# A change to a kernel

A Trainium2 kernel in raw Bass. Each change is traced through the code before it is run; then its result is given, and at the end why.

## The inputs

From the reference program:

~~~python
D_MODEL = 1024
BATCH = 1
SEQ = 256
DEPTH = 1
D_MIX = D_MODEL
ATTN_WIDTH = D_MIX // 2
N_DIFF_HEADS = 4
DIFF_HEAD_DIM = ATTN_WIDTH // (2 * N_DIFF_HEADS)
DIFF_V_DIM = 2 * DIFF_HEAD_DIM
ATTN_QK = N_DIFF_HEADS * 2 * DIFF_HEAD_DIM
POOL_WIDTH = D_MIX - ATTN_WIDTH
POOL_WINDOWS = (2, 4, 8, 16)
N_POOL_GROUPS = len(POOL_WINDOWS)
POOL_GROUP_DIM = POOL_WIDTH // N_POOL_GROUPS
D_IN_PROJ = 2 * ATTN_QK + ATTN_WIDTH + POOL_WIDTH
ROPE_THETA = 500000.0
ROPE_DIM = DIFF_HEAD_DIM // 4
Q_BLOCK = 128
N_EXPERTS = 32
TOP_K = 4
D_EXPERT = D_MODEL
SWIGLU_LIMIT = 7.0
SWIGLU_ALPHA = 1.702
MOE_BLOCK = 128
PLE_DIM = 256
EPS = 1e-6
N_Q_HEADS = 8
N_KV_HEADS = 2
GROUP = N_Q_HEADS // N_KV_HEADS
HEAD_DIM = 64
ROT_DIM = HEAD_DIM // 4
WINDOW = 128
ATTN_BLOCK = 128
ATTN_WIDTH_2 = N_Q_HEADS * HEAD_DIM
KV_WIDTH = N_KV_HEADS * HEAD_DIM
HGRN_HEADS = 4
HGRN_KEY_DIM = 128
HGRN_VAL_DIM = 128
HGRN_KEY_WIDTH = HGRN_HEADS * HGRN_KEY_DIM
HGRN_WIDTH = HGRN_HEADS * HGRN_VAL_DIM
def setup_inputs(seed=0):
    out = dict(first_inputs(seed))
    for name, value in second_inputs(seed + 1).items():
        if name != "x":
            out[name + "_2"] = value
    return out
def setup_inputs(seed=0):
    import zlib
    import numpy as np
    out = dict(_drawn_inputs(seed))
    spreads = {}
    factors = {'lam_k2': 5.372,
     'b_gate': 3.732,
     'b_up': 8.0,
     'b_down': 6.212,
     'ple_gate_norm': 6.747,
     'ple_post_norm': 5.24,
     'norm1_w_2': 4.134,
     'q_norm_w_2': 8.0,
     'k_norm_w_2': 7.299,
     'attn_sinks_2': 200.0,
     'hgrn_lower_bounds_2': 2.836,
     'hgrn_norm_w_2': 20.326,
     'b_router_group_2': 64.0,
     'b_router_expert_2': 64.0,
     'norm2_w_2': 8.0,
     'w_router_group_2': 3.638,
     'w_router_expert_2': 3.527,
     'w_gate_experts_2': 3.305,
     'w_up_experts_2': 3.115,
     'w_down_experts_2': 3.111}
    for name, (base, spread) in spreads.items():
        noise = np.random.default_rng([zlib.crc32(name.encode()), seed]).standard_normal(out[name].shape)
        drawn = base * np.exp(spread * noise) if base else spread * noise
        out[name] = __import__('jax').numpy.asarray(drawn.astype(out[name].dtype))
    for name, factor in factors.items():
        out[name] = (out[name] * factor).astype(out[name].dtype)
    return out
~~~

## The kernel

This version passes the check below. Parts that the changes do not touch are left out, as marked.

~~~python
import math
from contextlib import ExitStack
import numpy as np
import concourse.bass as bass
from concourse import mybir
from concourse.bass import ds
F32 = mybir.dt.float32
I32 = mybir.dt.int32
BF16 = mybir.dt.bfloat16
ALU = mybir.AluOpType
ACT = mybir.ActivationFunctionType
X = mybir.AxisListType.X
P = 128
T = 256
TT = T // P
D = 1024
DC = D // P
EPS = 1e-6
NEG = -1.0e30
E = 32
CAP, CAP2 = 64, 32
CAPS = (CAP, CAP2)
ROUNDS = (T // CAP, T // CAP2)
NLIST = 16
SLOTS = 6
# ... lines 26 to 28 left out
LEVELS = 7
LAMBDA_INIT = 0.8 - 0.6 * math.exp(-0.3 * 0)
# ... lines 31 to 37 stand in the diff
    sems = {}
    def sem(name):
        if name not in sems:
            sems[name] = ctx.enter_context(nc.semaphore(name))
        return sems[name]
    def sb(name, shape, dt=F32):
        return ctx.enter_context(nc.sbuf_tensor(name, shape, dt))
    with ctx:
        ring = sb("ring", [P, SLOTS, SLOT])
        h = sb("h", [P, TT, D])
        xs = sb("xs", [P, TT, D])
        xT = sb("xT", [P, DC, T])
        Z = sb("Z", [P, TT, 4864])
        scr = sb("scr", [P, 9216])
        ps = ctx.enter_context(nc.psum_tensor("ps", [P, 8, 512], F32))
        ident = sb("ident", [P, P])
        zeros = sb("zeros", [P, P])
        ones = sb("ones", [P, P])
        mask_own = sb("mask_own", [P, 2 * P])
        mask_win = sb("mask_win", [P, 2 * P])
        tri = sb("tri", [P, P])
        pair = sb("pair", [P, LEVELS - 1, P // 2])
        iota = sb("iota", [P, CAP])
        sel = sb("sel", [P, E + 1])
        pcol = sb("pcol", [P, 1])
        thr = sb("thr", [P, sum(ROUNDS) - 2])
        gcol = sb("gcol", [P, 5, DC])
# ... lines 65 to 78 left out
        sinks = sb("sinks", [P, 8])
        lbc = sb("lbc", [P, 2, 4])
# ... lines 81 to 87 stand in the diff
        qss, qms, qrt, qrs = (st[:, 8 + 32 * k:40 + 32 * k] for k in range(4))
        lam = st[:, 136:144]
# ... lines 90 to 100 left out
        bias_gu = Z[:, 0, 0:512]
# ... lines 102 to 106 left out
        part = scr[:, 2048:2304]
        STRIPS = (4, 2)
# ... lines 109 to 112 left out
        msk, gat, eqs, pre = (moe[:, 360 + 64 * k:424 + 64 * k].rearrange("p (a e) -> p a e", a=TT) for k in range(4))
        rank = moe[:, 616:1128].rearrange("p (a r) -> p a r", a=TT)
        top = moe[:, 1128:1144].rearrange("p (a k) -> p a k", a=TT)
        few = moe[:, 1144:1256]
        one_hot = moe[:, 1256:1384].rearrange("p (a s) -> p a s", a=TT)
        gated = moe[:, 1384:1640].rearrange("p (a n) -> p a n", a=TT)
        back = moe[:, 1640:1896]
        picked = moe[:, 1896:2408]
        hid = moe[:, 2408:2920]
        y = moe[:, 2920:3432]
# ... lines 123 to 128 stand in the diff
        PARTS = (K, Q, U, V)
        PART_LO = {Q: 0, K: 512, V: 1024, U: 1536}
        front = [cols("w_in", PART_LO[part], 512) for part in PARTS]
        front += [(w["w_out"][0].rearrange("(c p) n -> p c n", p=P)[:, :, 512 * k:512 * (k + 1)], DC, 512) for k in range(2)]
        def slot(s, c, n):
            return ring[:, s, 0:c * n].rearrange("p (c n) -> p c n", c=c)
        W2 = "w_in_2"
        def chunks(name, lo, n):
            return w[name][0].rearrange("(c p) n -> p c n", p=P)[:, :, lo:lo + n], DC, n
        middle = [(chunks("w_ple_gate", 0, 512), 3), (chunks("w_ple_gate", 512, 512), 4),
                  (chunks(W2, 0, 512), 6), (chunks(W2, 512, 256), 8), (chunks(W2, 768, 512), 10),
                  (chunks(W2, 1280, 512), 12), (chunks(W2, 1792, 512), 14), (chunks(W2, 2304, 512), 16),
                  (chunks(W2, 2816, 512), 18), (chunks(W2, 3328, 512), 20), (chunks(W2, 3840, 512), 22),
# ... lines 142 to 147 stand in the diff
        HC = (4, 2)
        GATES = ("w_gate", "w_gate_experts_2")
        UPS = ("w_up", "w_up_experts_2")
        DOWNS = ("w_down", "w_down_experts_2")
        PER = (6, 3)
        TOPK = (4, 2)
        NR = (32, 36)
        def expert_loads(k, e, s0):
            def src(name, text, **sizes):
# ... lines 157 to 174 left out
        PAIR = (1, 2)
        NEXT = (["one_hot", "one_hot", "bias", "picked"], ["one_hot", "one_hot", "picked"])
        OWN = (["gated", "gated", "gate_min", "clip", "prod", "hidden", "hid"], ["gated", "gated", "prod", "hidden"])
        AHEAD = ("one_hot", "picked", "rows", "gathered", "turned")
# ... lines 179 to 186 left out
        def done_by(q, who, step):
            return sem(f"m_{who}_{step}" if q[0] == "m" else q + who)
        def after(eng, k, q, who, step, p):
            eng.wait_ge(done_by(q, who, step), count(k, q, who, step, p))
        def stage(eng, k, q, n, s0, name):
            s = s0 + LAST[k][name]
            if q[0] == "m":
                eng.wait_ge(free[s], n + 1 + FREE0[k][s])
            else:
                eng.wait_ge(sem(f"over_free{k}_{s}"), n + 1)
# ... lines 197 to 220 left out
        totals, at = [fg], 0
# ... lines 222 to 225 left out
        full = [sem(f"slot_full{s}") for s in range(SLOTS)]
        free = [sem(f"slot_free{s}") for s in range(SLOTS)]
        block = ctx.enter_context(nc.Block())
        @block.sync
        def _(sp):
            for a in range(TT):
# ... lines 232 to 238 stand in the diff
                sp.dma_start(dst, src, allow_slow_non_contiguous=src.shape[-1] * src.ap[-1][0] != src.shape[-1])\
                    .then_inc(sem("late_loaded"), 16)
# ... lines 241 to 251 left out
            late(lbc[:, :, :], w["hgrn_lower_bounds_2"].rearrange("l (h p) -> p l h", p=P))
            late(hnorm[:, :], w["hgrn_norm_w_2"][0].partition_broadcast(P))
# ... lines 254 to 265 stand in the diff
                n = sp.value_load(lst[0:1, 0:1], min_val=0, max_val=NLIST)
                with sp.If(n > 0):
                    with sp.Fori(0, n) as i:
                        e = sp.value_load(lst[0:1, ds(i + 1, 1)], min_val=0, max_val=E - 1)
                        seen = [0] * SLOTS
                        for s, dst, src in expert_loads(k, e, 0):
                            if not seen[s]:
                                sp.wait_ge(free[s], E // PAIR[k] + FREE0[k][s])
                                sp.wait_ge(sem(f"over_free{k}_{s}"), i)
                            seen[s] = 1
                            sp.dma_start(dst, src).then_inc(sem(f"over_full{k}_{s}"), 16)
# ... lines 277 to 293 left out
        def _(pool):
            done = [0]
            def step(ins):
                ins.then_inc(sem("pool_chain"), 1)
                done[0] += 1
                pool.wait_ge(sem("pool_chain"), done[0])
# ... lines 300 to 304 left out
                               pattern=[[-1, P]], channel_multiplier=1).then_inc(sem("ident"), 1)
# ... lines 306 to 335 left out
            pool.wait_ge(sem("ident"), 1)
# ... lines 337 to 342 left out
            pool.memset(st[:, 152:153], 0.0).then_inc(sem("consts"), 1)
            pool.wait_ge(sem("mix_ready"), 4)
            for dst, src in ((wrt, w["w_router"][0].rearrange("(c p) e -> p c e", p=P)),
# ... lines 346 to 350 left out
                pool.dma_start(dst, src).then_inc(sem("router_loaded"), 16)
# ... lines 352 to 354 left out
            for level in range(LEVELS - 1):
                n = 2 ** level
# ... lines 357 to 363 stand in the diff
                             (wrt2[:, :, 4:36], w["w_router_expert_2"][0].rearrange("(c p) e -> p c e", p=P))):
                pool.dma_start(dst, src).then_inc(sem("router_loaded"), 16)
        @block.scalar
        def _(act):
            def load(dst, src, name="small_loaded"):
                act.dma_start(dst, src, allow_slow_non_contiguous=src.shape[-1] * src.ap[-1][0] != src.shape[-1]).then_inc(sem(name), 16)
# ... lines 370 to 394 left out
                act.wait_ge(sem("rstd"), 1)
# ... lines 396 to 441 left out
            def experts(k, ready):
# ... lines 443 to 457 left out
                def sigmoid(q, p, n, s0):
                    if k == 0:
                        after(act, k, q, "dve", "gate_min", p)
                        act.activation(act_t, act_g, ACT.Sigmoid, scale=1.702).then_inc(done_by(q, "act", "sigmoid"), 1)
                    else:
                        stage(act, k, q, n, s0, "gate_up")
                        act.activation(act_t[:, 0:128], bank(4)[:, 0:128], ACT.Sigmoid).then_inc(done_by(q, "act", "sigmoid"), 1)
                def leave_back(q, p):
                    after(act, k, q, "pe", "back", p)
                    act.copy(back, bank(7)[:, 0:T]).then_inc(done_by(q, "act", "back"), 1)
                def leave_hid(q, p):
                    after(act, k, q, "pe", "hid", p)
                    lo, n = ((T, T), (0, P))[k]
                    act.copy(hid[:, lo:lo + n], bank(7)[:, T:T + n]).then_inc(done_by(q, "act", "hid"), 1)
# ... lines 472 to 474 left out
                def leave_rows(q, p):
                    after(act, k, q, "pe", "gathered", p)
                    act.copy(rows[k], bank(6)[:, 0:(512, 256)[k]]).then_inc(done_by(q, "act", "rows"), 1)
                q = f"m{k}_"
                leave_rows(q, 0)
                if k == 0:
                    def chained(p):
                        sigmoid(q, p, p, 0)
                        leave_back(q, p)
                        leave_rows(q, p + 1)
                        leave_hid(q, p)
                        leave_y(q, p, p, 0)
# ... lines 487 to 489 left out
                    act.copy(pT, bank(5).rearrange("p (c t) -> p c t", c=2)).then_inc(sem("p_copied"), 1)
                    for a in range(TT):
                        act.wait_ge(sem("emb_copied"), a + 1)
                        act.activation(squares_out[:, a, :], emb[:, a, :], ACT.Square,
# ... lines 494 to 500 stand in the diff
                        sigmoid(q, p, n, s0)
                        leave_rows(q, p + 1)
# ... lines 503 to 512 left out
                act.wait_ge(sem("list"), k + 1)
# ... lines 514 to 524 left out
            act.wait_ge(sem("rstd"), 2)
# ... lines 526 to 532 left out
            act.wait_ge(sem("rstd"), 3)
# ... lines 534 to 586 left out
        def _(dve):
            done = [0]
            def step(ins):
                ins.then_inc(sem("dve_chain"), 1)
                done[0] += 1
                dve.wait_ge(sem("dve_chain"), done[0])
# ... lines 593 to 633 left out
            dve.reciprocal(rstd, rt).then_inc(sem("rstd"), 1)
            dve.wait_ge(sem("consts"), 1)
# ... lines 636 to 735 left out
            def experts(k):
# ... lines 737 to 782 left out
                tt(msk[:, :, :], msk[:, :, :], eqs[:, :, :], ALU.add).then_inc(sem("chosen"), 1)
                dve.wait_ge(sem("gate_exp"), 2 * k + TT)
                dve.wait_ge(sem("chosen"), k + 1)
# ... lines 786 to 800 left out
                def choose(q, r):
                    for a in range(TT):
                        ts(one_hot[:, a, 0:CAPS[k]], iota[:, 0:CAPS[k]], rank[:, a, ds(r, 1)], rstd[:, a:a + 1],
                           ALU.is_equal, ALU.mult)\
                            .then_inc(done_by(q, "dve", "one_hot"), 1)
                def choose_bias(q, e):
                    if k == 0:
                        dve.tensor_copy(pick_bias, sel[:, ds(e, 1)].broadcast_to([P, CAP])).then_inc(done_by(q, "dve", "bias"), 1)
                def gather(q, p):
                    after(dve, k, q, "pe", "turned", p)
                    c = (4, 2)[k]
                    by_chunk = dict(c=c, j=DC // c)
                    tt(picked[:, 0:DC * CAPS[k]].rearrange("p (c j s) -> p c j s", **by_chunk),
                       bank(6)[:, 0:DC * CAPS[k]].rearrange("p (c j s) -> p c j s", **by_chunk),
                       gcol[:, (F_NORM, N2_NORM)[k], :].rearrange("p (j c) -> p c j", **by_chunk)[:, :, :, None]
                       .broadcast_to([P, c, DC // c, CAPS[k]]), ALU.mult).then_inc(done_by(q, "dve", "picked"), 1)
                def gate(q, p, e, r):
                    for a in range(TT):
# ... lines 819 to 829 stand in the diff
                        stt(out=act_h, in0=act_h, scalar=1.0, in1=act_g, op0=ALU.add, op1=ALU.mult)\
                            .then_inc(done_by(q, "dve", "prod"), 1)
                        after(dve, k, q, "dve", "prod", p)
                        after(dve, k, q, "act", "sigmoid", p)
                        tt(act_h, act_h, act_t, ALU.mult).then_inc(done_by(q, "dve", "hidden"), 1)
                    else:
                        after(dve, k, q, "act", "sigmoid", p)
                        tt(act_g[:, 0:128], act_t[:, 0:128], bank(4)[:, 0:128], ALU.mult).then_inc(done_by(q, "dve", "prod"), 1)
                        after(dve, k, q, "dve", "prod", p)
                        tt(act_h[:, 0:128], act_g[:, 0:128], bank(4)[:, 128:256], ALU.mult)\
                            .then_inc(done_by(q, "dve", "hidden"), 1)
                def leave(q, p):
                    if k == 0:
# ... lines 843 to 871 stand in the diff
                step(tt(r1, r1, row[:, 1:17], ALU.add))
# ... lines 873 to 885 stand in the diff
                        dve.wait_ge(sem("emb_dense"), a + 1)
                        dve.tensor_copy(emb[:, a, :], ps[:, 4:6, :].rearrange("p b n -> p (b n)")).then_inc(sem("emb_copied"), 1)
                    dve.wait_ge(sem("emb_sumsq"), 2)
                    ts(qms[:, 0:2], qss[:, 0:2], 1.0 / D, EPS, ALU.mult, ALU.add).then_inc(sem("mean_sq"), 1)
                    dve.wait_ge(sem("root"), EMB_NTH)
                    step(dve.reciprocal(qrs[:, 0:2], qrt[:, 0:2]))
# ... lines 892 to 898 stand in the diff
                    def overlapped(p, n, s0):
                        choose(q, p + 1)
# ... lines 901 to 944 left out
                dve.reciprocal(rstd, rt).then_inc(sem("rstd"), 1)
# ... lines 946 to 967 left out
            dve.wait_ge(sem("rstd"), 3)
# ... lines 969 to 1057 left out
            for a in range(TT):
                dve.wait_ge(sem("products"), a + 1)
                tt(by_tile[:, :, a, :], bank(2 + a).rearrange("p (n t) -> p n t", n=4),
                   ident[:, None, :].broadcast_to([P, 4, P]), ALU.mult).then_inc(sem("chosen_A"), 1)
            dve.wait_ge(sem("g_sig"), 2)
            for a in range(TT):
                v = Z[:, a, 1280:1792]
# ... lines 1065 to 1071 stand in the diff
            copy_p(range(2))
            for k in range(3, 5):
# ... lines 1074 to 1124 left out
        def _(pe):
# ... lines 1126 to 1129 left out
            pe.wait_ge(sem("ident"), 1)
            for b in range(4):
                pe.wait_ge(sem(f"x_loaded{b // 2}"), 16)
                turn(bank(4 + b), h[:, b // 2, :], 4 * (b % 2), DC, 4, "norm_turned")
# ... lines 1134 to 1143 stand in the diff
            for j in range(6):
                project_in(j)
# ... lines 1146 to 1152 left out
            pe.wait_ge(sem("consts"), 1)
# ... lines 1154 to 1241 left out
            def experts(k):
# ... lines 1243 to 1261 left out
                pe.wait_ge(sem("chosen"), k + 1)
# ... lines 1263 to 1274 left out
                def gather_rows(q, p):
# ... lines 1276 to 1282 left out
                    last.then_inc(done_by(q, "pe", "gathered"), 1)
                def turn_rows(q, p):
                    after(pe, k, q, "act", "rows", p)
                    n = (4, 2)[k]
                    for c in range(n):
                        last = pe.transpose(bank(6)[:, c * P:(c + 1) * P], rows[k][:, c:n * P:n], ident[:, :])
                    last.then_inc(done_by(q, "pe", "turned"), 1)
                def halves(dst, lhsT, rhs, start):
                    for j in range(2):
# ... lines 1292 to 1314 stand in the diff
                        for c in range(DC):
                            chunk = 4 * (c % 2) + c // 2
# ... lines 1317 to 1320 left out
                        last.then_inc(freed(s), 1)
                def back_turn(q, p):
                    after(pe, k, q, "dve", "gated", p)
                    for a in range(TT):
                        last = pe.transpose(bank(7)[:, a * P:(a + 1) * P], gated[:, a], ident[:, :])
                    last.then_inc(done_by(q, "pe", "back"), 1)
                def hid_turn(q, p):
                    after(pe, k, q, "dve", "hidden", p)
                    for c in range(HC[0] if k == 0 else 0):
                        dst = bank(5)[:, c * P:(c + 1) * P] if c < HC[k] - 2 else bank(7)[:, T + c % 2 * P:T + (c % 2 + 1) * P]
                        last = pe.transpose(dst, act_h[:, c:FF[k] // 2:HC[k]], ident[:, :])
                    if k == 1:
                        last = pe.transpose(bank(7)[:, T:T + P], act_h[:, 0:P], ident[:, :])
                    last.then_inc(done_by(q, "pe", "hid"), 1)
                def down(q, p, s0, filled, freed):
                    after(pe, k, q, "act", "hid", p)
                    if k == 1:
                        filled(2)
                        v = slot(s0 + 2, 4, 1024)
                        for j in range(4):
                            for t in range(4):
                                last = pe.matmul(bank(5)[CAP2 * t:CAP2 * (t + 1), 0:T], hid[:, CAP2 * j:CAP2 * (j + 1)],
                                                 v[:, j, T * t:T * (t + 1)], start=j == 0, stop=True, skip_group_check=True)
                        last.then_inc(freed(2), 1)
# ... lines 1345 to 1356 stand in the diff
                    if k == 0:
                        for a in range(TT):
# ... lines 1359 to 1367 left out
                    last.then_inc(done_by(q, "pe", "scattered"), 1)
# ... lines 1369 to 1373 left out
                def main(n, s0):
                    def filled(s):
                        pe.wait_ge(full[s0 + s], 16 * LOADS[k][s] * (n + 1) + 16 * FULL0[k][s0 + s])
# ... lines 1377 to 1394 stand in the diff
                        if prev is not None:
                            scatter(q, prev)
                        back_turn(q, p)
                        gather_rows(q, p + 1)
                        after(pe, k, q, "act", "back", p)
# ... lines 1400 to 1405 stand in the diff
                    for a in range(TT):
# ... lines 1407 to 1417 left out
                    for a in range(TT):
                        if a == 1:
                            pe.wait_ge(sem("emb_copied"), 1)
                        for n in range(2):
                            for c in range(2):
                                last = pe.matmul(bank(4 + n), pT[:, c, a * P:(a + 1) * P], w_p[:, c, 512 * n:512 * (n + 1)],
# ... lines 1424 to 1430 stand in the diff
                    def overlapped(p, n, s0, prev=None):
# ... lines 1432 to 1450 left out
                pe.wait_ge(sem("list"), k + 1)
# ... lines 1452 to 1455 left out
                        def filled(s):
                            pe.wait_ge(sem(f"over_full{k}_{s}"), 16 * LOADS[k][s] * (p + 1))
                        def freed(s):
                            return sem(f"over_free{k}_{s}")
# ... lines 1460 to 1691 left out
~~~

## The check

Each version is built for the chip and then run in the instruction-level simulator with its race detector on. The run must end, and the outputs must be finite and agree with the reference within bounds. A version can fail by a data race, a semaphore race, a deadlock, NaN or inf, wrong values, a read of memory that it has not written, or a refusal by the build. The simulator fills memory that was never written with NaN and refuses most reads of bytes that still belong to an earlier tile.

## Change 1, to the kernel above

~~~diff
--- before.py
+++ after.py
@@ -31,7 +31,7 @@
 A_NORM, F_NORM, G_NORM, N1_NORM, N2_NORM = range(5)
 NORM_NTH = (1, 5, 7, 8, 11)
 QK_NTH, SUB_NTH, EMB_NTH, QK2_NTH, HG_NTH = (2, 3), 4, 6, 9, 10
-BIAS_AT, EMB_AT = 6, 12
+BIAS_AT, EMB_AT, EXTRA_AT = 6, 12, 18
 Q, K, U, V = range(4)
 def two_blocks(nc, w, out):
     ctx = ExitStack()
@@ -81,7 +81,7 @@
         lb = sb("lb", [P, 3, 4])
         hnorm = sb("hnorm", [P, P])
         st = sb("st", [P, 160])
-        lst = sb("lst", [1, 48], I32)
+        lst = sb("lst", [1, 80], I32)
         def bank(k):
             return ps[:, k, :]
         ss, ms, rt, rstd = (st[:, 2 * k:2 * k + 2] for k in range(4))
@@ -123,6 +123,14 @@
         pick_bias = moe[:, 3432:3432 + CAP]
         gates_T = moe[0:E, 3496:3496 + T]
         rows = (scr[:, 1024:1536], moe[:, 3432:3688])
+        spare = xs[:, :, :].rearrange("p a n -> p (a n)")
+        x_picked, x_hid, x_g, x_t, x_h, x_back = (spare[:, 256 * k:256 * (k + 1)] for k in range(6))
+        x_y = spare[:, 1536:2048]
+        order_row = spare[0:1, 0:224].rearrange("p (k n) -> p k n", n=56)
+        ORDER, RANK_OF_EXTRA, NO_RANK = 34, 68, ROUNDS[0] * E
+        X_PE = {name: n + 1 for n, name in enumerate(("gathered", "turned", "gate", "bias0", "bias1", "bias2", "up", "hid", "down", "back"))}
+        X_DVE = {name: n + 1 for n, name in enumerate(("one_hot", "picked", "min", "clip", "prod", "hidden", "gated"))}
+        X_ACT = {name: n + 1 for n, name in enumerate(("rows", "sigmoid", "hid", "y"))}
         def cols(name, lo, n):
             src = w[name][0].rearrange("(p c) n -> p c n", p=P)
             return src[:, :, lo:lo + n], src.shape[1], n
@@ -142,6 +150,7 @@
                   (chunks(W2, 4352, 512), 24), (cols("w_branch_attn_2", 0, 1024), 28),
                   (cols("w_branch_hgrn_2", 0, 1024), 32), (cols("w_out_2", 0, 512), 34), (cols("w_out_2", 512, 512), 36)]
         in_slot = [len(range(s, len(middle), SLOTS)) for s in range(SLOTS)]
+        FRONT_PIECES = [2] + [1] * (SLOTS - 1)
         FULL0 = ([1] * SLOTS, [1 + E + n for n in in_slot])
         FREE0 = ([0] * SLOTS, [E] * SLOTS)
         FF = (1024, 512)
@@ -232,7 +241,10 @@
                 sp.dma_start(h[:, a, :], w["x"][0, a * P:(a + 1) * P, :]).then_inc(sem(f"x_loaded{a}"), 16)
             sp.dma_start(gcol[:, A_NORM, :], w["attn_norm"][0].rearrange("(p c) -> p c", p=P)).then_inc(sem("gain_loaded"), 16)
             for s, (src, c, n) in enumerate(front):
-                sp.dma_start(slot(s, c, n), src).then_inc(full[s], 16)
+                per = c // FRONT_PIECES[s]
+                for part in range(FRONT_PIECES[s]):
+                    r = slice(part * per, (part + 1) * per)
+                    sp.dma_start(slot(s, c, n)[:, r, :], src[:, r, :]).then_inc(sem("first_half") if s == part == 0 else full[s], 16)
             n_late = [0]
             def late(dst, src):
                 n_late[0] += 1
@@ -254,12 +266,18 @@
             assert n_late[0] == N_LATE
             def experts(k, first):
                 for u in range(PAIR[k]):
-                    for s, dst, src in expert_loads(k, u, PER[k] * u):
+                    for s, dst, src in expert_loads(k, E - 1 if k == 0 else u, PER[k] * u):
                         first(s)
                         sp.dma_start(dst, src).then_inc(full[s], 16)
-                with sp.Fori(1, E // PAIR[k]) as n:
+                if k == 0:
+                    for s, dst, src in expert_loads(0, E - 2, 0):
+                        sp.wait_ge(free[s], 1)
+                        sp.dma_start(dst, src).then_inc(full[s], 16)
+                    sp.wait_ge(sem("list"), 1)
+                with sp.Fori(2 if k == 0 else 1, E // PAIR[k]) as n:
                     for u in range(PAIR[k]):
-                        for s, dst, src in expert_loads(k, n * PAIR[k] + u, PER[k] * u):
+                        e = sp.value_load(lst[0:1, ds(n + ORDER, 1)], min_val=0, max_val=E - 1) if k == 0 else n * PAIR[k] + u
+                        for s, dst, src in expert_loads(k, e, PER[k] * u):
                             sp.wait_ge(free[s], n + FREE0[k][s])
                             sp.dma_start(dst, src).then_inc(full[s], 16)
                 sp.wait_ge(sem("list"), k + 1)
@@ -357,7 +375,7 @@
                 v = pair[:, level, :].rearrange("p (b j) -> p b j", j=n)
                 select(v, ALU.is_ge, 0.0, 0, [[-2 * n, P // 2 // n], [0, n]], 1)
                 select(v, ALU.is_ge, 0.0, n - 1, [[2 * n, P // 2 // n], [0, n]], -1)
-            pool.memset(st[:, 153:154], 0.0).then_inc(sem("pairs"), 1)
+            pool.memset(st[:, 153:154], 0.0).then_inc(sem("consts"), 1)
             pool.wait_ge(sem("mixed"), 4)
             step(pool.memset(wrt2, 0.0))
             for dst, src in ((wrt2[:, :, 0:4], w["w_router_group_2"][0].rearrange("(c p) e -> p c e", p=P)),
@@ -494,7 +512,28 @@
                                        accum_out=qss[:, a:a + 1]).then_inc(sem("emb_sumsq"), 1)
                     act.wait_ge(sem("mean_sq"), EMB_NTH)
                     act.activation(qrt[:, 0:2], qms[:, 0:2], ACT.Sqrt).then_inc(sem("root"), 1)
-                    with act.Fori(EMB_AT, E) as p:
+                    with act.Fori(EMB_AT, EXTRA_AT) as p:
+                        chained(p)
+                    p = EXTRA_AT
+                    act.wait_ge(sem("x_pe"), X_PE["gathered"])
+                    act.copy(rows[0][:, 0:256], bank(6)[:, 0:256]).then_inc(sem("x_act"), 1)
+                    sigmoid(q, p, p, 0)
+                    leave_back(q, p)
+                    act.wait_ge(sem("x_dve"), X_DVE["min"])
+                    act.activation(x_t, x_g, ACT.Sigmoid, scale=1.702).then_inc(sem("x_act"), 1)
+                    leave_hid(q, p)
+                    act.wait_ge(sem("x_pe"), X_PE["hid"])
+                    act.copy(x_hid, bank(6)[:, 0:256]).then_inc(sem("x_act"), 1)
+                    act.wait_ge(sem("x_pe"), X_PE["down"])
+                    act.copy(y[:, 0:512], bank(7)).then_inc(done_by(q, "act", "y"), 1)
+                    leave_rows(q, p + 1)
+                    act.wait_ge(free[5], p + 1)
+                    act.copy(x_back, bank(5)[:, 256:512])
+                    for t in range(4):
+                        r, c = 64 * (t // 2), 256 * (t % 2)
+                        last = act.copy(x_y[r:r + 32, c:c + 256], bank(5)[32 * t:32 * (t + 1), 0:256])
+                    last.then_inc(sem("x_act"), 1)
+                    with act.Fori(EXTRA_AT + 1, E) as p:
                         chained(p)
                 else:
                     def overlapped(p, n, s0, prev=None):
@@ -819,11 +858,12 @@
                         ts(gated[:, a].rearrange("p (j s) -> p j s", s=CAPS[k]),
                            iota[:, None, 0:CAPS[k]].broadcast_to([P, P // CAPS[k], CAPS[k]]), rank[:, a, ds(r, 1)],
                            gat[:, a, ds(e, 1)], ALU.is_equal, ALU.mult).then_inc(done_by(q, "dve", "gated"), 1)
-                def activate(q, p, n, s0):
+                def activate(q, p, n, s0, ready=None):
+                    ready = ready or (lambda name: stage(dve, k, q, n, s0, name))
                     if k == 0:
-                        stage(dve, k, q, n, s0, "gate")
+                        ready("gate")
                         ts(act_g, bank(4), 7.0, None, ALU.min).then_inc(done_by(q, "dve", "gate_min"), 1)
-                        stage(dve, k, q, n, s0, "up")
+                        ready("up")
                         ts(act_h, bank(5), 7.0, -7.0, ALU.min, ALU.max).then_inc(done_by(q, "dve", "clip"), 1)
                         after(dve, k, q, "dve", "gate_min", p)
                         after(dve, k, q, "dve", "clip", p)
@@ -843,29 +883,59 @@
                         after(dve, k, q, "pe", "hid", p)
                         dve.tensor_copy(hid[:, 0:T], bank(5)[:, 0:T]).then_inc(done_by(q, "dve", "hid"), 1)
                 q = f"m{k}_"
-                choose(q, 0)
-                choose_bias(q, 0)
-                cnt, extra, start = few[0:E, 16:17], few[0:E, 17:18], few[0:E, 18:19]
+                choose(q, E - 1 if k == 0 else 0)
+                choose_bias(q, E - 1)
+                cnt, extra = few[0:E, 16:17], few[0:E, 17:18]
+                fits, start, before, first, below = (few[0:E, c:c + 1] for c in (18, 24 if k == 0 else 18, 25, 26, 27))
                 step(dve.tensor_copy(cnt, bank(5)[0:E, 64:65]))
                 over = few[0:E, 20:19 + ROUNDS[k]]
                 step(ts(over, thr[0:E, 0:ROUNDS[0] - 1] if k == 0 else thr[0:E, ROUNDS[0] - 1:], cnt, None, ALU.is_lt))
-                dve.tensor_reduce(extra, over, X, ALU.add).then_inc(sem("extra"), 1)
+                if k == 0:
+                    step(stt(out=fits, in0=cnt, scalar=96.0, in1=over[:, 0:1], op0=ALU.is_le, op1=ALU.mult))
+                    step(stt(out=fits, in0=pcol[0:E, :], scalar=float(E - 2), in1=fits, op0=ALU.is_lt, op1=ALU.mult))
+                dve.tensor_reduce(extra, over, X, ALU.add).then_inc(sem("listing_dve"), 1)
+                if k == 0:
+                    step(ts(rank[:, :, NO_RANK:NO_RANK + 1], base[:, :, 0:1], 0.0, -1000.0, ALU.mult, ALU.add))
                 for r in range(1, ROUNDS[k]):
                     ins = ranks_in(r)
                 step(ins)
-                dve.wait_ge(sem("starts"), k + 1)
-                step(dve.tensor_copy(start, bank(7)[0:E, 400:401]))
-                dve.wait_ge(sem("extra"), k + 1)
+                dve.wait_ge(sem("listing_pe"), 2 * k + 1)
+                if k == 0:
+                    step(dve.tensor_copy(few[0:E, 24:26], bank(7)[0:E, 400:402]))
+                    dve.wait_ge(sem("listing_dve"), 1)
+                    step(stt(out=first, in0=before, scalar=0.0, in1=fits, op0=ALU.is_equal, op1=ALU.mult))
+                    step(ts(below, before, 1.0, None, ALU.min))
+                    step(tt(start, start, below, ALU.subtract))
+                    step(tt(extra, extra, first, ALU.subtract))
+                else:
+                    step(dve.tensor_copy(start, bank(7)[0:E, 400:401]))
+                    dve.wait_ge(sem("listing_dve"), 3)
                 step(tt(few[0:E, 19:20], start, extra, ALU.add))
                 within = few[0:E, 32:48]
                 step(ts(few[0:E, 48:64], iota[0:E, 0:NLIST], few[0:E, 19:20], None, ALU.is_lt))
                 step(ts(within, iota[0:E, 0:NLIST], start, None, ALU.is_ge))
-                tt(within, within, few[0:E, 48:64], ALU.mult).then_inc(sem("within"), 1)
+                tt(within, within, few[0:E, 48:64], ALU.mult).then_inc(sem("listing_dve"), 1)
                 dve.wait_ge(sem("gates"), k + 1)
                 gather(q, 0)
-                dve.wait_ge(sem("rows"), k + 1)
+                dve.wait_ge(sem("listing_pe"), 2 * k + 2)
                 row = few[0:1, 64:112]
-                step(dve.tensor_copy(row[:, 0:33], bank(7)[0:1, 410:443]))
+                step(dve.tensor_copy(row[:, 0:35], bank(7)[0:1, 410:445]))
+                if k == 0:
+                    chosen, found = row[:, 33:34], row[:, 34:35]
+                    own, gap, place, rank_of = (row[:, c:c + 1] for c in (35, 36, 37, 38))
+                    by_place, moved = order_row[:, 0, 0:E + 1], order_row[:, 1, 0:E + 1]
+                    step(ts(own, found, -float(E - 1 - EXTRA_AT), float(E - 1 - EXTRA_AT), ALU.mult, ALU.add))
+                    step(tt(own, own, chosen, ALU.add))
+                    ts(rank_of, own, float(E - NO_RANK), found, ALU.add, ALU.mult)
+                    step(ts(gap, own, -1.0, float(E - 1 - EXTRA_AT), ALU.mult, ALU.add))
+                    step(ts(place, own, -float(E - 1), None, ALU.add))
+                    step(ts(by_place, iota[0:1, 0:E + 1], float(E - 1), -1.0, ALU.min, ALU.mult))
+                    step(ts(moved, by_place, place, gap, ALU.is_equal, ALU.mult))
+                    step(stt(out=moved, in0=moved, scalar=float(E - 1), in1=by_place, op0=ALU.add, op1=ALU.add))
+                    step(dve.tensor_copy(moved[:, EXTRA_AT:EXTRA_AT + 1], own))
+                    step(ts(rank_of, rank_of, float(NO_RANK), None, ALU.add))
+                    dve.tensor_copy(lst[0:1, ORDER:ORDER + E + 1], moved)
+                    dve.tensor_copy(lst[0:1, RANK_OF_EXTRA:RANK_OF_EXTRA + 1], rank_of)
                 r1 = row[:, 17:33]
                 step(tt(r1, iota[0:1, 0:NLIST], r1, ALU.subtract))
                 step(ts(r1, r1, 1.0, float(E), ALU.add, ALU.mult))
@@ -873,13 +943,53 @@
                 step(ts(r1, r1, float(ROUNDS[k] * E - 1), None, ALU.min))
                 dve.tensor_copy(lst[0:1, 0:33], row[:, 0:33]).then_inc(sem("list"), 1)
                 if k == 0:
+                    dve.wait_ge(sem("list"), 1)
+                    def at(p):
+                        return dve.value_load(lst[0:1, ds(p + ORDER, 1)], min_val=0, max_val=E - 1)
                     def chained(p):
-                        gate(q, p, p, p)
-                        choose(q, p + 1)
+                        own_e, next_e = at(p), at(p + 1)
+                        gate(q, p, own_e, own_e)
+                        choose(q, next_e)
                         activate(q, p, p, 0)
-                        choose_bias(q, p + 1)
+                        choose_bias(q, next_e)
                         leave(q, p)
                         gather(q, p + 1)
+                    def chained_with_extra(p):
+                        def x_done(ins):
+                            ins.then_inc(sem("x_dve"), 1)
+                        own_e, next_e = at(p), at(p + 1)
+                        r = dve.value_load(lst[0:1, RANK_OF_EXTRA:RANK_OF_EXTRA + 1], min_val=0, max_val=NO_RANK)
+                        gate(q, p, own_e, own_e)
+                        for a in range(TT):
+                            ins = ts(one_hot[:, a, 0:CAP2], iota[:, 0:CAP2], rank[:, a, ds(r, 1)], rstd[:, a:a + 1],
+                                     ALU.is_equal, ALU.mult)
+                        x_done(ins)
+                        dve.wait_ge(sem("x_pe"), X_PE["turned"])
+                        by_chunk = dict(c=2, j=4)
+                        x_done(tt(x_picked.rearrange("p (c j s) -> p c j s", **by_chunk),
+                                  bank(6)[:, 0:256].rearrange("p (c j s) -> p c j s", **by_chunk),
+                                  gcol[:, F_NORM, :].rearrange("p (j c) -> p c j", **by_chunk)[:, :, :, None]
+                                  .broadcast_to([P, 2, 4, CAP2]), ALU.mult))
+                        choose(q, next_e)
+                        activate(q, p, p, 0, lambda name: dve.wait_ge(sem("x_pe"), X_PE[name]))
+                        dve.wait_ge(free[3], p + 1)
+                        x_done(ts(x_g, bank(6)[:, 0:256], 7.0, None, ALU.min))
+                        x_done(ts(x_h, bank(6)[:, 256:512], 7.0, -7.0, ALU.min, ALU.max))
+                        leave(q, p)
+                        dve.wait_ge(sem("x_dve"), X_DVE["clip"])
+                        x_done(stt(out=x_h, in0=x_h, scalar=1.0, in1=x_g, op0=ALU.add, op1=ALU.mult))
+                        dve.wait_ge(sem("x_dve"), X_DVE["prod"])
+                        dve.wait_ge(sem("x_act"), X_ACT["sigmoid"])
+                        x_done(tt(x_h, x_h, x_t, ALU.mult))
+                        choose_bias(q, next_e)
+                        after(dve, 0, q, "pe", "back", p)
+                        for a in range(TT):
+                            ins = ts(gated[:, a].rearrange("p (j s) -> p j s", s=CAP),
+                                     iota[:, None, :].broadcast_to([P, P // CAP, CAP]), rank[:, a, ds(r, 1)],
+                                     gat[:, a, ds(own_e, 1)], ALU.is_equal, ALU.mult)
+                        x_done(ins)
+                        gather(q, p + 1)
+                        dve.wait_ge(sem("x_pe"), X_PE["back"])
                     with dve.Fori(0, EMB_AT) as p:
                         chained(p)
                     for a in range(TT):
@@ -892,7 +1002,10 @@
                     for a in range(TT):
                         ins = stt(out=emb[:, a, :], in0=emb[:, a, :], scalar=qrs[:, a:a + 1], in1=post, op0=ALU.mult, op1=ALU.mult)
                     step(ins)
-                    with dve.Fori(EMB_AT, E) as p:
+                    with dve.Fori(EMB_AT, EXTRA_AT) as p:
+                        chained(p)
+                    chained_with_extra(EXTRA_AT)
+                    with dve.Fori(EXTRA_AT + 1, E) as p:
                         chained(p)
                     after(dve, k, q, "dve", "picked", E)
                 else:
@@ -1065,7 +1178,7 @@
                 step(tt(v, v, g_sig[a], ALU.mult))
                 v = v.rearrange("p (g d) -> p g d", d=P)
                 tt(v, v, hnorm[:, None, :].broadcast_to([P, 4, P]), ALU.mult).then_inc(sem("g_silu"), 1)
-            dve.wait_ge(sem("pairs"), 1)
+            dve.wait_ge(sem("consts"), 2)
             dve.wait_ge(sem("chosen_A"), 2)
             for k in range(3):
                 level(k)
@@ -1134,10 +1247,12 @@
             def project_in(j):
                 u, a = j // 2, j % 2
                 pe.wait_ge(sem("norm_xT"), 2 * a + 2)
-                pe.wait_ge(full[u], 16)
+                pe.wait_ge(*((full[u], 16) if j else (sem("first_half"), 16)))
                 if j >= 2:
                     pe.wait_ge(sem("z_copied"), j - 1)
                 for c in range(DC):
+                    if j == 0 and c == DC // 2:
+                        pe.wait_ge(full[0], 16)
                     last = pe.matmul(bank(j % 2), xT[:, c, a * P:(a + 1) * P], slot(u, DC, 512)[:, c, :],
                                      start=c == 0, stop=c == DC - 1)
                 last.then_inc(sem("proj"), 1)
@@ -1292,23 +1407,27 @@
                         last = pe.matmul(dst[CAP * j:CAP * (j + 1)], lhsT, rhs(j), start=start, stop=True,
                                          skip_group_check=True)
                     return last
+                def gate_up_bias(q, p):
+                    after(pe, k, q, "dve", "picked", p)
+                    after(pe, k, q, "dve", "bias", p)
+                    for r in range(4):
+                        rows32 = slice(E * r, E * (r + 1))
+                        pe.matmul(bank(4 + r // 2)[CAP * (r % 2):CAP * (r % 2 + 1)], pick_bias[rows32, :], bias_gu[rows32, :],
+                                  start=True, stop=True, skip_group_check=True)
+                def gate_up_slot(s, s0, filled):
+                    filled(s)
+                    v = slot(s0 + s, 4, 1024)
+                    for c in range(4):
+                        last = halves(bank(4 + s // 2), picked[:, (2 * c + s % 2) * CAP:(2 * c + s % 2 + 1) * CAP],
+                                      lambda j: v[:, c, 512 * j:512 * (j + 1)], False)
+                    return last
                 def gate_up(q, p, s0, filled, freed):
+                    if k == 0:
+                        gate_up_bias(q, p)
+                        for s in range(4):
+                            gate_up_slot(s, s0, filled).then_inc(freed(s), 1)
+                        return
                     after(pe, k, q, "dve", "picked", p)
-                    if k == 0:
-                        after(pe, k, q, "dve", "bias", p)
-                        for r in range(4):
-                            rows32 = slice(E * r, E * (r + 1))
-                            pe.matmul(bank(4 + r // 2)[CAP * (r % 2):CAP * (r % 2 + 1)], pick_bias[rows32, :], bias_gu[rows32, :],
-                                      start=True, stop=True, skip_group_check=True)
-                        for i, b in enumerate((4, 5)):
-                            for s in range(2):
-                                filled(2 * i + s)
-                                v = slot(s0 + 2 * i + s, 4, 1024)
-                                for c in range(4):
-                                    last = halves(bank(b), picked[:, (2 * c + s) * CAP:(2 * c + s + 1) * CAP],
-                                                  lambda j: v[:, c, 512 * j:512 * (j + 1)], False)
-                                last.then_inc(freed(2 * i + s), 1)
-                        return
                     for s in range(2):
                         filled(s)
                         v = slot(s0 + s, DC, 512)
@@ -1345,12 +1464,14 @@
                         return
                     after(pe, k, q, "dve", "hid", p)
                     for g in range(2):
-                        filled(4 + g)
-                        v = slot(s0 + 4 + g, 4, 1024)
-                        for c in range(HC[0]):
-                            last = halves(bank(7), hid[:, c * P + CAP * g:c * P + CAP * (g + 1)],
-                                          lambda j: v[:, c, 512 * j:512 * (j + 1)], g == 0 and c == 0)
-                        last.then_inc(freed(4 + g), 1)
+                        down_slot(g, s0, filled).then_inc(freed(4 + g), 1)
+                def down_slot(g, s0, filled):
+                    filled(4 + g)
+                    v = slot(s0 + 4 + g, 4, 1024)
+                    for c in range(HC[0]):
+                        last = halves(bank(7), hid[:, c * P + CAP * g:c * P + CAP * (g + 1)],
+                                      lambda j: v[:, c, 512 * j:512 * (j + 1)], g == 0 and c == 0)
+                    return last
                 def scatter(q, p):
                     after(pe, k, q, "act", "back", p)
                     after(pe, k, q, "act", "y", p)
@@ -1377,18 +1498,23 @@
                     return s0, filled, lambda s: free[s0 + s]
                 q = f"m{k}_"
                 gather_rows(q, 0)
-                pe.wait_ge(sem("extra"), k + 1)
+                pe.wait_ge(sem("listing_dve"), 2 * k + 1)
                 if k == 0:
                     pe.wait_ge(sem("gates_copied"), 1)
-                pe.matmul(bank(7)[0:E, 400:401], tri[0:E, 0:E], few[0:E, 17:18], start=True, stop=True)\
-                    .then_inc(sem("starts"), 1)
+                width = (2, 1)[k]
+                pe.matmul(bank(7)[0:E, 400:400 + width], tri[0:E, 0:E], few[0:E, 17:17 + width], start=True, stop=True)\
+                    .then_inc(sem("listing_pe"), 1)
                 turn_rows(q, 0)
-                pe.wait_ge(sem("within"), k + 1)
-                row = bank(7)[0:1, 410:443]
+                pe.wait_ge(sem("listing_dve"), 2 * k + 2)
+                row = bank(7)[0:1, 410:445]
+                if k == 0:
+                    first = few[0:E, 26:27]
+                    pe.matmul(row[:, 33:34], first, pcol[0:E, :], start=True, stop=True)
+                    pe.matmul(row[:, 34:35], first, ones[0:E, 0:1], start=True, stop=True)
                 pe.matmul(row[:, 0:1], ones[0:E, 0:1], few[0:E, 17:18], start=True, stop=True)
                 pe.matmul(row[:, 1:17], pcol[0:E, :], few[0:E, 32:48], start=True, stop=True)
-                pe.matmul(row[:, 17:33], few[0:E, 18:19], few[0:E, 32:48], start=True, stop=True)\
-                    .then_inc(sem("rows"), 1)
+                pe.matmul(row[:, 17:33], few[0:E, (24, 18)[k]:(25, 19)[k]], few[0:E, 32:48], start=True, stop=True)\
+                    .then_inc(sem("listing_pe"), 1)
                 if k == 0:
                     def chained(p, prev):
                         gate_up(q, p, *main(p, 0))
@@ -1400,6 +1526,93 @@
                         hid_turn(q, p)
                         turn_rows(q, p + 1)
                         down(q, p, *main(p, 0))
+                    def x_gate_up(s, chunks=range(4)):
+                        v, out = slot(s, 4, 1024), 256 * (s // 2)
+                        for c in chunks:
+                            cc = 4 * (s % 2) + c
+                            chunk = 4 * (cc % 2) + cc // 2
+                            for t in range(4):
+                                last = pe.matmul(bank(6)[32 * t:32 * (t + 1), out:out + 256], x_picked[:, 32 * chunk:32 * (chunk + 1)],
+                                                 v[:, c, t:1024:4], start=cc == 0, stop=True, skip_group_check=True)
+                        return last
+                    def x_bias(r):
+                        if r:
+                            pe.wait_ge(sem("x_pe"), X_PE[f"bias{r - 1}"])
+                        rows32 = slice(E * r, E * (r + 1))
+                        for t in range(4):
+                            last = pe.matmul(bank(6)[32 * t:32 * (t + 1), P * r:P * (r + 1)], pick_bias[rows32, 0:32],
+                                             bias_gu[rows32, t:512:4], start=False, stop=True, skip_group_check=True)
+                        if r < 3:
+                            last.then_inc(sem("x_pe"), 1)
+                    def chained_with_extra(p):
+                        _, filled, freed = main(p, 0)
+                        pe.wait_ge(sem("x_dve"), X_DVE["one_hot"])
+                        for a in range(TT):
+                            for j in range(4):
+                                last = pe.matmul(bank(6)[32 * j:32 * (j + 1), 0:256].rearrange("p (q c) -> p q c", c=2),
+                                                 one_hot[:, a, 0:32], h[:, a, :].rearrange("p (q c) -> p q c", c=DC)[:, :, 2 * j:2 * (j + 1)],
+                                                 start=a == 0, stop=a == TT - 1, skip_group_check=True)
+                        last.then_inc(sem("x_pe"), 1)
+                        gate_up_bias(q, p)
+                        gate_up_slot(0, 0, filled)
+                        pe.wait_ge(sem("x_act"), X_ACT["rows"])
+                        for c in range(2):
+                            last = pe.transpose(bank(6)[:, c * P:(c + 1) * P], rows[0][:, c:256:2], ident[:, :])
+                        last.then_inc(sem("x_pe"), 1)
+                        gate_up_slot(1, 0, filled).then_inc(sem("x_pe"), 1)
+                        pe.wait_ge(sem("x_dve"), X_DVE["picked"])
+                        x_gate_up(0).then_inc(freed(0), 1)
+                        x_bias(0)
+                        x_gate_up(1, range(2))
+                        x_bias(1)
+                        x_gate_up(1, range(2, 4)).then_inc(freed(1), 1)
+                        gate_up_slot(2, 0, filled)
+                        x_gate_up(2).then_inc(freed(2), 1)
+                        x_bias(2)
+                        gate_up_slot(3, 0, filled).then_inc(sem("x_pe"), 1)
+                        x_gate_up(3, range(2))
+                        x_bias(3)
+                        x_gate_up(3, range(2, 4)).then_inc(freed(3), 1)
+                        scatter(q, p - 1)
+                        back_turn(q, p)
+                        after(pe, k, q, "act", "back", p)
+                        hid_turn(q, p)
+                        after(pe, k, q, "act", "hid", p)
+                        after(pe, k, q, "dve", "hid", p)
+                        down_slot(0, 0, filled)
+                        pe.wait_ge(sem("x_dve"), X_DVE["hidden"])
+                        for j in range(2):
+                            last = pe.transpose(bank(6)[:, j * P:(j + 1) * P], x_h[:, j * P:(j + 1) * P], ident[:, :])
+                        last.then_inc(sem("x_pe"), 1)
+                        down_slot(1, 0, filled).then_inc(sem("x_pe"), 1)
+                        pe.wait_ge(sem("x_act"), X_ACT["hid"])
+                        gather_rows(q, p + 1)
+                        pe.wait_ge(sem("x_dve"), X_DVE["gated"])
+                        for a in range(TT):
+                            last = pe.transpose(bank(5)[:, T + a * P:T + (a + 1) * P], gated[:, a], ident[:, :])
+                        last.then_inc(sem("x_pe"), 1)
+                        for g in range(2):
+                            v = slot(4 + g, 4, 1024)
+                            for c in range(4):
+                                for t in range(4):
+                                    last = pe.matmul(bank(5)[32 * t:32 * (t + 1), 0:256], x_hid[:, g * P + 32 * c:g * P + 32 * (c + 1)],
+                                                     v[:, c, 256 * t:256 * (t + 1)], start=g == 0 and c == 0, stop=True, skip_group_check=True)
+                            last.then_inc(freed(4 + g), 1)
+                            if g == 0:
+                                turn_rows(q, p + 1)
+                        scatter(q, p)
+                        pe.wait_ge(sem("x_act"), X_ACT["y"])
+                        gate_up(q, p + 1, *main(p + 1, 0))
+                        for a in range(TT):
+                            for j in range(2):
+                                pe.matmul(bank(2 * a + j), x_back[64 * j:64 * j + 32, a * P:(a + 1) * P], x_y[64 * j:64 * j + 32, :],
+                                          start=False, stop=True, skip_group_check=True)
+                        back_turn(q, p + 1)
+                        gather_rows(q, p + 2)
+                        after(pe, k, q, "act", "back", p + 1)
+                        hid_turn(q, p + 1)
+                        turn_rows(q, p + 2)
+                        down(q, p + 1, *main(p + 1, 0))
                     chained(0, None)
                     with pe.Fori(0, BIAS_AT - 1) as n:
                         chained(n + 1, n)
@@ -1424,7 +1637,10 @@
                                                  start=c == 0, stop=c == 1)
                         last.then_inc(sem("emb_dense"), 1)
                     pe.wait_ge(sem("emb_copied"), 2)
-                    with pe.Fori(EMB_AT - 1, E - 1) as n:
+                    with pe.Fori(EMB_AT - 1, EXTRA_AT - 1) as n:
+                        chained(n + 1, n)
+                    chained_with_extra(EXTRA_AT)
+                    with pe.Fori(EXTRA_AT + 1, E - 1) as n:
                         chained(n + 1, n)
                     scatter(q, E - 1)
                 else:
~~~

### Trace

1. Hunks in order.
 - Constants: `EXTRA_AT = 18`; `lst` grows from 48 to 80 ints (+128 bytes).
 - Views `x_*` and `order_row` over `xs`; counters `X_PE`, `X_DVE`, `X_ACT`; `FRONT_PIECES`.
 - SP: front slot 0 is loaded in two pieces; experts of k=0 are loaded in an order read from `lst`.
 - Pool: `pairs` becomes a second `consts` increment.
 - ACT: one extra pass at p=18 (banks 5, 6, 7).
 - DVE: `activate` takes `ready`; the listing gets `fits`, `first`, `below` and an order row; loops split at 18.
 - PE: split wait in `project_in`; `gate_up` and `down` refactored; listing matmuls; `chained_with_extra` on banks 0-7.

2. Front load. Slot 0 has c=8, so per=4; part 0 posts `first_half` to 16, part 1 posts `full[0]` to 16. PE j=0 waits `first_half`, then at c=4 `pe.wait_ge(full[0], 16)`; j=1 waits `full[0]`. Each slot still posts 16 once, so `FULL0` stays true.

3. `consts`. Both increments come from Pool memsets; the waits are 1 and 2. The second memset follows the chained selects of `pair`, as the old `pairs` one did. No printed line still waits on `pairs`.

4. Listing semaphores. DVE posts `listing_dve` 1 (extra) and 2 (within) for k=0, 3 and 4 for k=1; PE waits 2k+1 and 2k+2. PE posts `listing_pe` 1, 2, 3, 4; DVE waits the same formula. DVE rewrites `extra` only after `listing_pe` 1, hence after the PE read.
 Columns of `few` for k=0: 16, 17, 18 (fits), 19, 20-22 (over), 24-27, 32-63, and row 64-102 of 112. For k=1 `over` is 20-26, but columns 24-27 have no other use there. `few[17:19]` gives two columns in bank 7 at 400:402, both copied. The row is 35 wide, 410:445, and columns 33 and 34 get their own matmuls before the copy.

5. Order arithmetic. Is the permutation right? `by_place` = -min(i,31). With own=5: place=-26, so i=26 matches, gap=13-5=8, moved=8+31-26=13, the expert of place 18; place 18 becomes 5. With none found, own=13, gap=0, and place 18 holds 13. With own=0, places 31 and 32 both become 13; 32 only feeds the surplus choose and choose_bias. `fits` demands pcol<30, so places 0 and 1 stay 31 and 30, which SP loads without reading the list. `rank_of` = (own-96)*1+128 = own+32, the round-1 column, or 128 when none. Rank has 256 columns per a, and column 128 is written with -1000 before use. `lst` indices reach 34+32=66 and 68, below 80.

6. Does dropping `first` from the list keep the others right? A fitting expert has 64<cnt<=96, so extra=1 becomes 0; later starts fall by `below`=1. The overflow list shrinks by exactly the item handled at p=18.

7. SP order. It loads 31, then 30 after `free[s]`>=1, then waits `list` 1. Could this lock? `list` comes from DVE and PE work before expert 0, needing no further SP load; n=2..31 then waits `free[s]`>=n. Full counts remain 32 per slot.

8. X counters. PE posts gathered 1, turned 2, gate 3, bias0 4, bias1 5, bias2 6, up 7, hid 8, down 9, back 10: code order matches, with `x_bias(2)` before slot 3. DVE: one_hot, picked, min, clip, prod, hidden, gated = 1..7. ACT: rows, sigmoid, hid, y = 1..4. `free` 0-5 each get one increment at p=18.

9. Bank 6 at p=18. PE gathers after `x_dve` 1; DVE issued `gather(q, 18)`, which reads bank 6, before that, and its queue is strict FIFO. ACT copies after gathered; PE turns after rows; DVE reads after turned; PE overwrites after picked. `x_gate_up(2)` starts with start=True and clears the bits of the bank in each quadrant. Does it lose the gate half? All gate and bias writes to columns 0:256 precede it; the Trainium skill's PSUM page states that only bits are cleared, not data. DVE reads after `free[3]`>=19; hid transposes wait `hidden`; `gather_rows(19)` waits `x_act` hid.

10. Row tiles. `x_bias(r)` uses partitions 32r, all writing the same quadrants of bank 6. The Trainium skill's PSUM page says different row tiles may not access one bank at once. `pe.wait_ge(sem("x_pe"), X_PE[f"bias{r - 1}"])` separates them. The late x scatter uses rows 0 and 64 into banks 2a and 2a+1, which differ.

11. Layouts. Gather gives chunk 2j+c at x_picked index 4c+j; `chunk = 4 * (cc % 2) + cc // 2` agrees. Units are 4n+t; bias uses `t:512:4` per 512-half, r giving columns 128r. x_hid column gP+32c holds unit 512g+4n+c, equal to the main path's hid layout for slot 4+g. x_y puts outputs 0:512 at rows 0:32, 512:1024 at rows 64:96; x_back has copies of the 64 slots at rows 0 and 64, the first 32 used.

12. Bank 5. Gated transposes write 256:512 after `gated`; DVE's clip and its hid copy of 0:256 precede that on its queue. x down writes 0:256, start on its first chunk; transposed data stays. ACT reads after `free[5]`>=19, and `gate_up(19)` waits `y`.
 Bank 7: down slots follow both hid waits; ACT copies after down; `scatter(q, 18)` waits `y`.

13. Deadlock at p=18. PE needs rows 19 before g=1; ACT posts it after y (down, 9) and before `free[5]`. DVE's gated needs back 18, posted earlier; `gather(q, 19)` needs turned 19, between g=0 and g=1; DVE then waits back 10, already posted. `choose_bias` follows `free[3]`, after the last PE use of `pick_bias`. The next gate write waits back 10. No cycle appears. PE resumes with chained(20, 19) up to chained(31, 30).

14. `xs` lifetime. The order row is written by DVE after `chosen`; x_* are used at p=18 only. Whether `emb` or another view lies in `xs` is in left-out lines; nothing printed says so. Semaphores: five names go, six arrive; the total cannot be formed.

15. The riskiest new access is the reuse of bank 6 for three roles, closed by `hidden`, `x_act` hid and `free[3]`; the hidden uses of `xs` and the semaphore total remain unseen. No fault follows from printed lines, so the forecast is a pass.

Verdict before the run: it passes the check (chance of passing: 75 in 100).

### Result

The version passed the check. It also gave the right result on a Trainium2 chip.

## Why change 1 passed

A near version failed with a data race:

~~~text
PsumBankConflict: PSUM bank conflict (core 0): PE WRITE(ps) and the earlier PE WRITE(ps) both use PSUM bank 6, partitions 0-31, and nothing orders them: the earlier instruction is PE instruction #1570 and engine PE is only synchronized with PE instructions through #1545. PSUM collision: two Tensor Engine matmuls from different row tiles (stationary operands at SBUF partitions 0 and 32, tiling mode 32x32) write the same PSUM bank quadrant (partitions 0-31 and 0-31) without ordering. The PE array runs different row tiles of one tiling mode concurrently; on trn2 this is NRT error 1004 (PSUM_COLLISION) at 4 or more fp32 columns per matmul and silently wrong sums at 1-2 columns.
[cut]
~~~

From that version to this one:

~~~diff
--- before.py
+++ after.py
@@ -129,5 +129,5 @@
         order_row = spare[0:1, 0:224].rearrange("p (k n) -> p k n", n=56)
         ORDER, RANK_OF_EXTRA, NO_RANK = 34, 68, ROUNDS[0] * E
-        X_PE = {name: n + 1 for n, name in enumerate(("gathered", "turned", "gate", "up", "hid", "down", "back"))}
+        X_PE = {name: n + 1 for n, name in enumerate(("gathered", "turned", "gate", "bias0", "bias1", "bias2", "up", "hid", "down", "back"))}
         X_DVE = {name: n + 1 for n, name in enumerate(("one_hot", "picked", "min", "clip", "prod", "hidden", "gated"))}
         X_ACT = {name: n + 1 for n, name in enumerate(("rows", "sigmoid", "hid", "y"))}
@@ -1514,5 +1514,5 @@
                 pe.matmul(row[:, 0:1], ones[0:E, 0:1], few[0:E, 17:18], start=True, stop=True)
                 pe.matmul(row[:, 1:17], pcol[0:E, :], few[0:E, 32:48], start=True, stop=True)
-                pe.matmul(row[:, 17:33], few[0:E, 18:19], few[0:E, 32:48], start=True, stop=True)\
+                pe.matmul(row[:, 17:33], few[0:E, (24, 18)[k]:(25, 19)[k]], few[0:E, 32:48], start=True, stop=True)\
                     .then_inc(sem("listing_pe"), 1)
                 if k == 0:
@@ -1537,8 +1537,12 @@
                         return last
                     def x_bias(r):
+                        if r:
+                            pe.wait_ge(sem("x_pe"), X_PE[f"bias{r - 1}"])
                         rows32 = slice(E * r, E * (r + 1))
                         for t in range(4):
-                            pe.matmul(bank(6)[32 * t:32 * (t + 1), P * r:P * (r + 1)], pick_bias[rows32, 0:32],
-                                      bias_gu[rows32, t:512:4], start=False, stop=True, skip_group_check=True)
+                            last = pe.matmul(bank(6)[32 * t:32 * (t + 1), P * r:P * (r + 1)], pick_bias[rows32, 0:32],
+                                             bias_gu[rows32, t:512:4], start=False, stop=True, skip_group_check=True)
+                        if r < 3:
+                            last.then_inc(sem("x_pe"), 1)
                     def chained_with_extra(p):
                         _, filled, freed = main(p, 0)
~~~

The easiest place to break is `x_bias`. It is called for r = 0 to 3 and takes its stationary operand from `pick_bias[rows32, 0:32]`, at partitions 0, 32, 64 and 96, which makes four different row tiles. Every call writes all four quadrants of bank 6 through `bank(6)[32 * t:32 * (t + 1), P * r:P * (r + 1)]`. Disjoint columns do not help. The PSUM skill page forbids different row tiles from writing one bank at once and leaves the ordering to software. The message states the same rule and gives NRT error 1004 at 4 or more fp32 columns; each matmul here writes 128.

The near version has no wait between the calls that covers the previous call. Its message names bank 6, partitions 0-31, stationary partitions 0 and 32 and mode 32x32, and says PE is synchronized with itself only through #1545, before #1570. The pair is therefore likely `x_bias(0)` and `x_bias(1)` at t = 0.

This version adds `bias0` to `bias2` to `X_PE`, posts on the last matmul of each of the first three calls, and waits `X_PE[f"bias{r - 1}"]` before the next. The counts are gathered 1, turned 2, gate 3, bias 4, 5, 6, up 7, so each wait names the previous call's completion. The same diff also moves the k = 0 operand of the `row[:, 17:33]` matmul from column 18, which holds `fits`, to column 24, which holds `start`; the message does not concern that line.

The trace in hindsight. The forecast was right. Step 10 decided it: it named the row tiles, the shared quadrants and the closing wait, and step 8 had the counts right.

Step 4's "columns 33 and 34 get their own matmuls" holds only under `if k == 0:`; at k = 1 the 35-wide copy reads older bank 7 contents there, which nothing uses. Step 15 ranked bank 6's changing roles as riskiest, while the near run points to `x_bias`.

Step 6 rested on the left-out fills of `thr` and `tri`; step 14 left the other uses of `xs` and the semaphore total open. The passing check settles these for the inputs tested, and the chip run gave the right result too.

To carry over. When small-K matmuls of one tiling mode whose stationary operands start at different 32-partition rows write one PSUM bank and quadrant, check for a wait on the Tensor Engine itself that covers the earlier one, or an explicit drain, between them; disjoint columns and intervening full-height matmuls did not count as ordering in this case.
